# A change to a kernel

A Trainium2 kernel in raw Bass. Each change is traced through the code before it is run; then its result is given, and at the end why.

## The inputs

From the reference program:

~~~python
D_MODEL = 1024
BATCH = 1
SEQ = 512
DEPTH = 2
ROPE_THETA = 10000.0
QBLOCK = 128
NORM_EPS = 1e-6
NEG_INF = -1e30
MLA_HEADS = 8
MLA_Q_LORA = 384
MLA_KV_LORA = 256
MLA_NOPE = 64
MLA_ROPE = 32
MLA_V = 64
SWA_HEADS = 8
SWA_KV_HEADS = 2
SWA_HD = 64
SWA_WINDOW = 128
DIFF_HEADS = 4
DIFF_HD = 64
FOX_HEADS = 8
FOX_HD = 64
FORGET_BIAS_MEAN = 3.0
EVEN_WIDTH = MLA_HEADS * MLA_V + SWA_HEADS * SWA_HD
ODD_WIDTH = DIFF_HEADS * 2 * DIFF_HD + FOX_HEADS * FOX_HD
EVEN_SPLITS = [MLA_Q_LORA, MLA_KV_LORA, MLA_ROPE, SWA_HEADS * SWA_HD,
               SWA_KV_HEADS * SWA_HD, SWA_KV_HEADS * SWA_HD, EVEN_WIDTH]
ODD_SPLITS = [DIFF_HEADS * 2 * DIFF_HD, DIFF_HEADS * 2 * DIFF_HD, DIFF_HEADS * 2 * DIFF_HD,
              FOX_HEADS * FOX_HD, FOX_HEADS * FOX_HD, FOX_HEADS * FOX_HD, FOX_HEADS, ODD_WIDTH]
EVEN_IN = sum(EVEN_SPLITS)
ODD_IN = sum(ODD_SPLITS)
DEPTH_2 = 1
HEAD_DIM = D_MODEL // 16
NSA_HEADS = 6
NSA_KV_GROUPS = 2
CMP_BLOCK = 32
CMP_STRIDE = 16
def setup_inputs(seed=0):
    out = dict(first_inputs(seed))
    for name, value in second_inputs(seed + 1).items():
        if name != "x":
            out[name + "_2"] = value
    return out
def setup_inputs(seed=0):
    import zlib
    import numpy as np
    out = dict(_drawn_inputs(seed))
    spreads = {}
    factors = {'b_ada': 2.783,
     'g_pre': 4.689,
     'g_post': 5.957,
     'ev_q_norm': 8.0,
     'ev_kv_norm': 8.0,
     'ev_sinks': 8.0,
     'od_subln': 8.0,
     'cmp_pos_2': 8.0,
     'w_ck1_2': 4.346,
     'w_ck2_2': 4.326,
     'hg_norm_w_2': 5.814,
     'rel_bias_2': 4.435}
    for name, (base, spread) in spreads.items():
        noise = np.random.default_rng([zlib.crc32(name.encode()), seed]).standard_normal(out[name].shape)
        drawn = base * np.exp(spread * noise) if base else spread * noise
        out[name] = jnp.asarray(drawn.astype(out[name].dtype))
    for name, factor in factors.items():
        out[name] = (out[name] * factor).astype(out[name].dtype)
    return out
~~~

## The kernel

This version passes the check below. Parts that the changes do not touch are left out, as marked.

~~~python
from contextlib import ExitStack
import math
import numpy as np
import concourse.bass as bass
from concourse import mybir
F32 = mybir.dt.float32
ALU = mybir.AluOpType
ACT = mybir.ActivationFunctionType
AX = mybir.AxisListType
P = 128
D = 1024
S = 512
T = S // P
KT = D // P
NEG = -1e30
QL, KVL, RD = 384, 256, 32
NH = 8
MN = 64
MQ = MN + RD
DH = 4
LAM_INIT = 0.8 - 0.6 * math.exp(-0.3 * 1)
EPS = 1e-6
NG, HPG, NSH = 2, 3, 6
CB, CS = 32, 16
NC = (S - CB) // CS + 1
SBH, HGH = 4, 6
ALPHA = 2 ** 0.25
LN_EPS = 1e-5
LOG_FLOOR = float(np.log(np.float32(1e-30)))
CLAMP = 80.0
NLEV = 7
HB = 64
HP = 3
GW = NLEV * HB
ADA = 3 * D
def bucket_onehots():
    dist = np.arange(-511, 513)
    n = np.maximum(dist, 0)
    large = 16 + (np.log(np.maximum(n, 1).astype(np.float32) / np.float32(16))
                  / np.float32(math.log(128 / 16)) * np.float32(16)).astype(np.int32)
    b = np.where(n < 16, n, np.clip(large, 0, 31))
    b = np.where(dist < 0, 32, b)
    fwd = (np.arange(33)[:, None] == b[None, :]).astype(np.float32)
    return np.ascontiguousarray(fwd[:, 1022:382:-1])
def constants():
# ... lines 46 to 60 left out
    for l in range(NLEV - 1):
        h = 1 << l
        lev.append((s // (2 * h) == t // (2 * h)) & (s % (2 * h) < h) & (t % (2 * h) >= h))
    lev.append(s == t)
    c["levels"] = np.concatenate(lev, 1).astype(np.float32)
    end = np.arange(NC) * CS + CB - 1
# ... lines 67 to 70 left out
FILLERS = [
    [(("w", "gate0", 0), [("gate0", 0, i) for i in range(1, T)]),
     (("w", "gate0", 1), [("gate0", 1, i) for i in range(T)])]
    + [(("ada", *chunk_), [(("adag", chunk_[0], chunk_[1] - 4) if chunk_[1] >= 4 else ("adac", *chunk_))])
       for chunk_ in ((0, 4), (1, 0), (0, 5), (1, 1), (1, 4), (1, 2), (1, 5), (1, 3))],
    [(("w", "gate1", 0), [("gate1", 0, i) for i in range(2, T)]),
     (("w", "ff"), [("ff",)]),
     (("w", "fq"), [("fq", m) for m in range(4)]),
     (("w", "fk"), [("fk", m) for m in range(4)]),
     (("w", "fv"), [("fv", i) for i in range(T)]),
     (("w", "gate1", 1), [("gate1", 1, i) for i in range(T)])],
    [(("w", "nz"), [("nz", i) for i in range(1, T)]),
     (("w", "sbqk"), [("sbq", 0), ("sbq", 1), ("sbk", 0), ("sbk", 1)]),
     (("w", "sbvz"), [("sbvz", i) for i in range(T)]),
     (("w", "hf"), [("hf", m) for m in range(3)]),
     (("w", "hz"), [("hz", i) for i in range(T)]),
     (("w", "hq"), [("hq", m) for m in range(3)]),
     (("w", "hi"), [("hi", i) for i in range(T)])],
]
POOL_ADA = [(1, c) for c in range(4)]
HT_FIRST = 6
SPREAD = [[(7, 24), (8, 40)], [(15, 15), (4, 31)], [(21, 68), (4, 14)]]
UNITS = {"adac": 4}
def filler_schedule(L):
    names = [t for _, tiles in FILLERS[L] for t in tiles]
    counts, done = [], []
    for n, steps in SPREAD[L]:
        mine, names = names[:n], names[n:]
        ends, total = [], 0
        for t in mine:
            total += UNITS.get(t[0], KT)
            ends.append((total, t))
        at = 0
        for k in range(1, steps + 1):
            upto = total * k // steps
            counts.append(upto - at)
            done.append([t for e, t in ends if at < e <= upto])
            at = upto
    assert not names
    return counts, done
def pr_plan():
    jobs, chunks = [], []
    def chunk(name, names):
        chunks.append(name)
        jobs.extend(names)
        chunk_end[name] = len(jobs)
    chunk_end = {}
    def transposes(name):
        jobs.extend((name, i) for i in range(T))
    def out_proj(L):
        for k in range(T):
            jobs.extend([("mT", L, k, 0), ("mT", L, k, 1)])
        chunks.append(("wo", L, 0))
        chunks.append(("wo", L, 1))
        for i in range(T):
            for h in range(2):
                jobs.append(("y", L, i, h))
        chunk_end[("wo", L, 0)] = chunk_end[("wo", L, 1)] = len(jobs)
    def fillers(L):
        for name, tiles in FILLERS[L]:
            chunk(name, tiles)
    jobs.append(("cols",))
    for c in range(3):
        chunk(("ada", 0, c), [("adac", 0, c)])
    jobs.extend(("hT", 0, k) for k in range(HT_FIRST))
    chunk(("ada", 0, 3), [("adac", 0, 3)])
    jobs.extend(("hT", 0, k) for k in range(HT_FIRST, KT))
    chunk(("w", "cq"), [("cq", i) for i in range(T)])
    chunk(("w", "ckv"), [("ckv", i) for i in range(T)])
    jobs.append(("relrow", 0))
    jobs.append(("relrow", 1))
    transposes("cqT")
    transposes("ckvT")
    for w, t in (("uq", "mqT"), ("ukv", "mkT")):
        u = []
        for i in range(T + 1):
            if i < T:
                u += [(w, i, 0), (w, i, 1)]
            if i >= 1:
                u += [(t, i - 1, 0), (t, i - 1, 1)]
        chunk(("w", w), u)
    def with_transposes(a, b):
        u = []
        for i in range(T):
            u.append((a, i))
            if i >= 1:
                u.append((b, i - 1))
        return u + [(b, T - 1)]
    chunk(("w", "sq"), with_transposes("sq", "sqT"))
    chunk(("w", "skv"), with_transposes("skv", "skT"))
    jobs.append(("gate0", 0, 0))
    fillers(0)
    out_proj(0)
    jobs.extend(("hT", 1, k) for k in range(KT))
    chunk(("w", "dq"), with_transposes("dq", "dqT"))
    chunk(("w", "dk"), with_transposes("dk", "dkT"))
    chunk(("w", "dv"), [("dv", i) for i in range(T)])
# ... lines 168 to 201 left out
OUT_SPREAD = [8, 4, 4, 8]
RING = 3
WCOLS = KT * 512
SIG_CLAMP = 44.0
NP = 4
HG_EARLY = (78, 84)
LOOK = 2
_CONSTS = ["cos_head", "sin_head", "cos_lat", "sin_lat", "causal", "strict", "window", "ident",
           "levels", "cmp_ok", "onehot_r"]
def two_block_kernel(nc, A, C, out):
    jobs, chunks, chunk_end = pr_plan()
    prn = {name: n for n, name in enumerate(jobs)}
    beside = {t for L in range(3) for _, tiles in FILLERS[L] for t in tiles}
    beside |= {("gate0", 0, 0), ("gate1", 0, 0), ("gate1", 0, 1), ("nz", 0)}
    bank_of, nth, per_bank, turn = [], [], [0] * 8, [0, 0]
# ... lines 217 to 223 left out
    with ExitStack() as ctx:
        def sb(name, shape):
            return ctx.enter_context(nc.sbuf_tensor(name, shape, F32))
        def bank(name):
            return ctx.enter_context(nc.psum_tensor(name, [P, 512], F32))
        def sem(name):
            return ctx.enter_context(nc.semaphore(name))
        PR = [bank(f"PR{i}") for i in range(2)]
        SCB = ctx.enter_context(nc.psum_tensor("SC", [P, 1024], F32))
        PTB = ctx.enter_context(nc.psum_tensor("PT", [P, 1024], F32))
        SC = [SCB[:, 0:512], SCB[:, 512:1024]]
        PT = [PTB[:, 0:512], PTB[:, 512:1024]]
        GB = [v[:, :].rearrange("p (r n) -> p r n", r=2) for v in (SCB, PTB)]
        OB = [bank(f"OB{i}") for i in range(2)]
        JB = PR + SC + PT + OB
        ring = sb("ring", [P, RING, WCOLS])
        x = sb("x", [P, T, D])
        hT = sb("hT", [P, KT, S])
        tok = sb("tok", [P, T, D])
        stage = sb("stage", [P, 3072])
        pts = sb("pts", [P, 2, 512])
        t1 = sb("t1", [P, 512])
        t2 = sb("t2", [P, 512])
        d1 = sb("d1", [P, 512])
        d2 = sb("d2", [P, 512])
        d3 = sb("d3", [P, 512])
        trig = sb("trig", [P, 2 * T * 64])
        cosh_ = trig[:, 0:256].rearrange("p (i d) -> p i d", i=T)
        sinh_ = trig[:, 256:512].rearrange("p (i d) -> p i d", i=T)
        acc = trig[:, 0:384]
        cosl = sb("cosl", [P, T, RD])
        sinl = sb("sinl", [P, T, RD])
        causal = sb("causal", [P, 512])
        window = sb("window", [P, 256])
        ident = sb("ident", [P, P])
        grow = sb("grow", [P, 1024])
        vrows = sb("vrows", [77, P])
        cols = sb("cols", [P, 77])
        cT = cols[:, 0:8]
        bcol = cols[:, 8:40].rearrange("p (l k) -> p l k", l=2)
        gpre = cols[:, 40:56].rearrange("p (l k) -> p l k", l=2)
        qn, kvn, pos2 = cols[:, 56:59], cols[:, 59:61], cols[:, 61:77]
        ones = sb("ones", [P, 1])
        cond = sb("cond", [P, KT])
        modc = sb("modc", [P, 16])
        acol = sb("acol", [P, KT])
        sink = sb("sink", [P, 2, NH])
        ss = sb("ss", [P, 8])
        rv = sb("rv", [P, 8])
        rr = sb("rr", [P, 8])
        rt = sb("rt", [P, 8])
        lamr = sb("lamr", [P, 4, 64])
        lam = sb("lam", [P, 8])
        subln = sb("subln", [P, 2 * MN])
        rsum = sb("rsum", [P, 16, NH])
        nmax = sb("nmax", [P, 16, NH])
        esink = sb("esink", [P, 16, NH])
        fbias = sb("fbias", [NH, 1])
        fr = sb("fr", [P, 16])
# ... lines 283 to 316 left out
        Y = [arena[:, o:o + NLEV * 384].rearrange("p (l m t) -> p l m t", l=NLEV, m=3)
# ... lines 318 to 346 left out
        nfrow = arena[0:NH, 16896:17408]
        pr_done = sem("pr_done")
        pr_free = [sem(f"pr_free{i}") for i in range(8)]
        w_in = [sem(f"w_in{i}") for i in range(RING)]
        v_in = sem("v_in")
        x_in = sem("x_in")
# ... lines 353 to 359 left out
        frow_in = sem("frow_in")
        rel_out = sem("rel_out")
        rel_in = sem("rel_in")
        y_out = sem("y_out")
        act_seq = sem("act_seq")
        dve_seq = sem("dve_seq")
        pool_own = sem("pool_own")
        pool_seq = sem("pool_seq")
        rs_v = sem("rs_v")
        rs_e = sem("rs_e")
        sq_s = sem("sq_s")
        exp_b = sem("exp_b")
        exp_c = sem("exp_c")
        cond_s = sem("cond_s")
        acp_s = sem("acp_s")
        acc_s = sem("acc_s")
        xn_s = sem("xn_s")
        x_s = sem("x_s")
        mod_s = sem("mod_s")
        sil_c = sem("sil_c")
        sil_s = sem("sil_s")
        lam_a = sem("lam_a")
        lam_b = sem("lam_b")
        ff_a = sem("ff_a")
        ff_b = sem("ff_b")
        frow_s = sem("frow_s")
        ybuf_s = sem("ybuf_s")
        mean_s = sem("mean_s")
        blk_s = sem("blk_s")
        ge_a = sem("ge_a")
        ge_b = sem("ge_b")
# ... lines 391 to 430 left out
        def steps(L):
            mine = [v for v, e in enumerate(v_units) if e[0] == L]
            s_all = [s for s, e in enumerate(s_units) if e[0] == L]
            nxt = s_all[0]
            for v in mine:
                need = s_no[v_units[v][3][-1]]
                upto = min(need + LOOK, s_all[-1])
                new = list(range(nxt, upto + 1))
                nxt = max(nxt, upto + 1)
                yield v, v_units[v], new
# ... lines 441 to 466 left out
        def value_blocks(su):
# ... lines 468 to 482 left out
            return [a2["sbv"][:, k, h * 64:h * 64 + 64] for k in range(i + 1)]
        def take(eng, name):
            p = prn[name]
            eng.wait_ge(pr_done, p + 1)
            return JB[bank_of[p]]
        def drained(eng, name):
            p = prn[name]
            for b in range(8):
                got = [q for q in range(max(0, p - 15), p + 1) if bank_of[q] == b]
                if got:
                    eng.wait_ge(pr_free[b], nth[got[-1]])
        def banks_back(eng, name):
            for b in range(2, 8):
                last = [q for q in range(prn[name] + 1) if bank_of[q] == b][-1]
                eng.wait_ge(pr_free[b], nth[last])
        def used(eng, name):
            eng.wait_ge(pr_done, prn[name] + 1)
        OFF1 = {n: o for n, o in zip(("dq", "dk", "dv", "fq", "fk", "fv", "ff", "gate"),
                                     (0, 512, 1024, 1536, 2048, 2560, 3072, 3080))}
        def wsrc(w, c0, n):
            return w[:, c0:c0 + n].rearrange("(k p) n -> p k n", p=P)
        def chunk_parts(name):
            kind = name[0]
            if kind == "ada":
                return KT, 512, [(slice(0, 512), wsrc(A["w_ada"][name[1]], 512 * name[2], 512))]
            if kind == "wo":
                w = {0: A["ev_w_out"][0], 1: A["od_w_out"][0], 2: A["w_out_2"][0]}[name[1]]
                return KT, 512, [(slice(0, 512), wsrc(w, 512 * name[2], 512))]
            n = name[1]
            ev, od, w2 = A["ev_w_in"][0], A["od_w_in"][0], A["w_in_2"][0]
            if n in ("uq", "ukv"):
# ... lines 514 to 518 left out
            if n == "nq":
                w = w2[:, 0:384].rearrange("(k p) (g m d) -> m p k g d", p=P, g=NG, m=3)
                return KT, 384, [((m, g), w[m][:, :, g, :]) for m in range(3) for g in range(NG)]
            at = {"cq": (ev, 0, 384), "ckv": (ev, 384, 288), "sq": (ev, 672, 512), "skv": (ev, 1184, 256),
                  "kvc": (w2, 384, 512), "kw": (w2, 896, 274), "nz": (w2, 1170, 384),
# ... lines 524 to 538 left out
        chunk_no = {c: n for n, c in enumerate(chunks)}
        w_val, w_view, filled = {}, {}, [0] * RING
# ... lines 541 to 545 left out
        def rows(ap, n, at=0):
            return bass.AP(ap.tensor, ap.offset + at, [[0, P], [1, n]])
        scr = nc.dram_tensor("rel_rows", [NSH, P, 640], F32, kind="Internal").ap()
        block = ctx.enter_context(nc.Block())
        @block.sync
        def _(sp):
            for n, c in enumerate(chunks):
                if n >= RING:
                    sp.wait_ge(pr_done, chunk_end[chunks[n - RING]])
                if c == ("w", "gate0", 0):
                    used(sp, ("ukv", T - 1, 1))
# ... lines 557 to 564 left out
                for where, src in chunk_parts(c)[2]:
                    if isinstance(where, tuple):
                        dst = w_view[c][:, :, where[0] * P + where[1] * MN:where[0] * P + where[1] * MN + MN]
                    else:
                        dst = w_view[c][:, :, where]
                    sp.dma_start(dst, src).then_inc(w_in[n % RING], 16)
                if c == ("w", "kvc"):
                    sp.wait_ge(rel_out, 16)
# ... lines 573 to 580 left out
        def _(pe):
            count = [0]
            def begin(name):
                p = prn[name]
                assert p == count[0], (name, p, count[0])
                count[0] += 1
                if nth[p] > 1:
                    pe.wait_ge(pr_free[bank_of[p]], nth[p] - 1)
                return JB[bank_of[p]]
            def weights(c):
                pe.wait_ge(w_in[chunk_no[c] % RING], w_val[c])
                return w_view[c]
            def contract(dst, lhs, rhs, K):
                for k in range(K):
                    mm = pe.matmul(dst, lhs(k), rhs(k), start=(k == 0), stop=(k == K - 1))
                return mm
            def token_major(name, W, i, c0, n, src=hT, K=KT):
                b = begin(name)
                contract(b[:, 0:n], lambda k: src[:, k, i * P:i * P + P], lambda k: W[:, k, c0:c0 + n],
                         K).then_inc(pr_done, 1)
            def feature_major(name, W, c0, m=P):
                b = begin(name)
                contract(b[0:m, :], lambda k: W[:, k, c0:c0 + m], lambda k: hT[:, k, :], KT).then_inc(pr_done, 1)
            def transposes(name, srcs, m=P):
                b = begin(name)
                for j, s in enumerate(srcs):
                    tr = pe.transpose(b[0:m, j * P:j * P + P], s, ident[:, :])
                tr.then_inc(pr_done, 1)
            FEATURE = {"fq": P, "fk": P, "ff": NH, "sbq": P, "sbk": P, "hf": P, "hq": P}
            WIDTH = {"nz": 384, "hi": 384, "hz": 384}
            def tile_matmuls(name):
                kind = name[0]
                W = None if kind == "adac" else weights(chunk_of[name])
                b = begin(name)
                if kind == "adac":
                    n = POOL_ADA.index(name[1:])
                    pe.wait_ge(acp_s, n + 1)
                    for m in range(4):
                        mm = pe.matmul(b[:, m:m + 1], pool_sums[n % 2][:, m * P:m * P + P], ones[:, :],
                                       start=True, stop=True)
                        if m == 3:
                            mm.then_inc(pr_done, 1)
                        yield
                    return
                for k in range(KT):
# ... lines 626 to 636 left out
                    if k == KT - 1:
                        mm.then_inc(pr_done, 1)
                    yield
            def whole_tile(name):
                for _ in tile_matmuls(name):
                    pass
            def make_hT(L, upto=KT, first=0):
                src = x if L == 2 else tok
                for k in range(first, upto):
                    if k == 0:
                        if L == 2:
                            pe.wait_ge(x_s, 2 * T)
                        else:
                            pe.wait_ge(xn_s, T * (L + 1))
                    transposes(("hT", L, k), [src[:, i, k * P:k * P + P] for i in range(T)])
                if upto == KT:
                    drained(pe, ("hT", L, KT - 1))
            def attention(L):
                def values(v):
# ... lines 656 to 664 left out
                    for n, vb in enumerate(blocks):
                        rows_ = blocks_seen(su[2]) if su[0] == "cmp" else P
                        mm = pe.matmul(ob[:, h * w:h * w + w], pts[0:rows_, v % 2, n * P:n * P + P], vb,
                                       start=(n == 0), stop=(n == len(blocks) - 1))
                    mm.then_inc(pv_done, 1)
                first = True
                counts, _ = schedule[L]
                fill = (None for _, tiles in FILLERS[L] for t in tiles for _ in tile_matmuls(t))
                def filler(n):
                    for _ in range(n):
                        next(fill)
                for r, (v, (_, g, j, sus), new) in enumerate(steps(L)):
                    for s in new:
# ... lines 678 to 684 left out
                        q, k, _, _, n = score_operands(s_units[s][2])
                        pe.matmul(SC[s % 2][:, 0:n], q, k, start=True, stop=True).then_inc(s_done, 1)
                    more = counts[r] if r < len(counts) else 0
                    filler(more // 2)
# ... lines 689 to 708 left out
            def output_tile(i):
                for g in range(2):
                    b = begin(("mT", 2, i, g))
                    for j in range(4):
# ... lines 713 to 716 left out
                        if j == 3:
                            tr.then_inc(pr_done, 1)
                        yield
                drained(pe, ("mT", 2, i, 1))
                for h in range(2):
                    W = weights(("wo", 2, h))
                    b = begin(("y", 2, i, h))
                    for k in range(KT):
                        mm = pe.matmul(b[:, :], hT[:, k, i * P:i * P + P], W[:, k, :], start=(k == 0), stop=(k == KT - 1))
                        if k == KT - 1:
                            mm.then_inc(pr_done, 1)
                        yield
            def out_proj(L):
# ... lines 730 to 734 left out
                    for g in range(2):
                        transposes(("mT", L, i, g), [tok[:, i, (4 * g + j) * P:(4 * g + j + 1) * P] for j in range(4)])
                drained(pe, ("mT", L, T - 1, 1))
                W = [weights(("wo", L, h)) for h in range(2)]
                for i in range(T):
                    for h in range(2):
                        token_major(("y", L, i, h), W[h], i, 0, 512)
            pe.wait_ge(v_in, 16 * N_V)
            b = begin(("cols",))
            pe.transpose(b[:, 0:77], vrows[:, :], ident[0:77, 0:77]).then_inc(pr_done, 1)
            pe.wait_ge(pool_seq, 1)
            pe.wait_ge(cond_s, 1)
            for c in range(4):
                if c == 3:
                    make_hT(0, upto=HT_FIRST)
                if c % 2 == 0:
                    W = weights(("ada", 0, c))
                    b = begin(("adac", 0, c))
                    for m in range(4):
                        mm = contract(b[:, m:m + 1], lambda k: W[:, k, m * P:m * P + P],
                                      lambda k: cond[:, k:k + 1], KT)
                else:
                    pe.wait_ge(acc_s, c // 2 + 1)
                    b = begin(("adac", 0, c))
                    for m in range(4):
                        mm = pe.matmul(b[:, m:m + 1], (d1, d2)[c // 2][:, m * P:m * P + P], ones[:, :],
                                       start=True, stop=True)
                mm.then_inc(pr_done, 1)
            make_hT(0, first=HT_FIRST)
            W = weights(("w", "cq"))
            for i in range(T):
                token_major(("cq", i), W, i, 0, 384)
            W = weights(("w", "ckv"))
            for i in range(T):
                token_major(("ckv", i), W, i, 0, 288)
            pe.wait_ge(oh_in, 32)
            pe.wait_ge(pool_seq, 2)
            for r in range(2):
                b = begin(("relrow", r))
                pe.matmul(b[0:NSH, 0:320], tbl, onehot_r[:, 320 * r:320 * r + 320],
                          start=True, stop=True).then_inc(pr_done, 1)
            for i in range(T):
                if i == 0:
# ... lines 778 to 782 left out
            for w, src, K, n, tr_name, tile in (("uq", a0["cqT"], 3, 384, "mqT", qtok),
                                                ("ukv", a0["ckvT"], 2, 512, "mkT", ktok)):
                W = weights(("w", w))
# ... lines 786 to 794 left out
            def roped(name, n, nt, tile):
                W = weights(("w", name[0]))
                for i in range(T + 1):
                    if i < T:
                        token_major((name[0], i), W, i, 0, n)
                    if i >= 1:
                        drained(pe, (name[0], i - 1))
                        transposes((name[1], i - 1), [tile[:, (i - 1) % 2, k * P:k * P + P] for k in range(nt)])
# ... lines 803 to 811 left out
            W = weights(("w", "dv"))
# ... lines 813 to 821 left out
            W = weights(("w", "kvc"))
# ... lines 823 to 826 left out
            W = weights(("w", "kw"))
# ... lines 828 to 830 left out
            W = weights(("w", "nq"))
            for m in range(3):
                feature_major(("nq", m), W, m * P)
            for n, name in (("k", "ckh"), ("v", "cvh")):
                W = weights(("w", f"c{n}1"))
                pe.wait_ge(blk_s, 1 if n == "k" else 2)
                b = begin((name,))
                contract(b[:, 0:NG * NC], lambda k: W[:, k, :], lambda k: blk[n][:, k, :], 16).then_inc(pr_done, 1)
            drained(pe, ("cvh",))
            b = begin(("kcT",))
            pe.matmul(b[0:MN, 0:NG * NC], a2["ck2"], a2["hk"], start=True, stop=True).then_inc(pr_done, 1)
            for g in range(NG):
                b = begin(("vcT", g))
                pe.matmul(b[0:NC, 0:MN], a2["hv"][:, g * NC:g * NC + NC], a2["cv2"],
                          start=True, stop=True).then_inc(pr_done, 1)
            whole_tile(("nz", 0))
            pe.wait_ge(rel_in, 16)
# ... lines 848 to 854 left out
            for c in range(T):
# ... lines 856 to 859 left out
                def level_products(m):
# ... lines 861 to 874 left out
                    for r in range(2):
                        q = slice(MN * r, MN * r + MN)
                        mm = pe.matmul(GB[n % 2][0:HB, r, GW:GW + HB], Y[c % 2][q, NLEV - 1, m, 0:HB],
                                       Y[c % 2][q, NLEV - 1, m, HB:P], start=True, stop=True)
                    mm.then_inc(g_done, 1)
                def outputs(m):
                    n = c * HP + m
# ... lines 882 to 890 left out
                    for r in range(2):
                        h = 2 * m + r
                        mm = pe.matmul(OB[c % 2][:, h * MN:h * MN + MN], att[n % 2][:, r, :],
                                       a2["hi"][:, c, h * MN:h * MN + MN],
                                       start=(c == 0), stop=(c == 0 or r == 1))
                    mm.then_inc(ho_done, 1)
                beside_it = output_tile(c - 1) if c else iter(())
                def feed(k):
                    for _ in range(OUT_SPREAD[k]):
                        next(beside_it, None)
# ... lines 901 to 912 left out
                if c < T - 1:
                    drained(pe, ("kbT", c))
                    b = begin(("st", c))
                    for m in range(3):
                        mm = pe.matmul(b[:, m * P:m * P + P], kbT[:, m * P:m * P + P],
                                       a2["hi"][:, c, m * P:m * P + P], start=True, stop=True)
                    mm.then_inc(pr_done, 1)
            for _ in output_tile(T - 1):
                pass
        @block.scalar
        def _(act):
            seen = Ticks()
            def link(ins):
                n = seen.next("act_seq")
                ins.then_inc(act_seq, 1)
                act.wait_ge(act_seq, n)
            def give(ins, s, value):
                ins.then_inc(s, 1)
                act.wait_ge(s, value)
            def release(ins, name):
                p = prn[name]
                give(ins, pr_free[bank_of[p]], nth[p])
            def hear(s, key):
                act.wait_ge(s, seen.next(key))
            def say(ins, s, key):
                give(ins, s, seen.next(key))
            def copy(dst, src, scale=1.0):
                return act.activation(dst, src, ACT.Copy, scale=scale)
            def rsqrt(n=1):
                hear(rs_v, "rs_v")
                link(act.activation(rr[:, 0:n], rv[:, 0:n], ACT.Ln))
                say(act.activation(rr[:, 0:n], rr[:, 0:n], ACT.Exp, scale=-0.5), rs_e, "rs_e")
            def token_square(name, n):
                b = take(act, name)
                say(act.activation(t1[:, 0:n], b[:, 0:n], ACT.Square, accum_out=ss[:, 0:1]), sq_s, "sq_s")
                rsqrt()
            gates_seen = []
            def exp_neg(name, n):
                t = (t1, t2)[len(gates_seen) % 2][:, 0:n]
                gates_seen.append(name)
                hear(sil_c, "sil_c")
                link(act.activation(t, t, ACT.Exp, scale=-1.0))
                link(act.activation(t, t, ACT.Ln, bias=1.0))
                say(act.activation(t, t, ACT.Exp, scale=-1.0), sil_s, "sil_s")
            def heads(v, j=4):
                return v.rearrange("p (j t) -> p j t", j=j)
            def hT_even(L):
                if L < 2:
                    act.wait_ge(mod_s, L + 1)
                for k in range(0, KT, 2):
                    b = take(act, ("hT", L, k))
                    if L < 2:
                        ins = act.activation(hT[:, k, :], b[:, :], ACT.Identity, scale=acol[:, k:k + 1],
                                             bias=modc[:, k:k + 1])
                    else:
                        ins = copy(hT[:, k, :], b[:, :])
                    release(ins, ("hT", L, k))
# ... lines 970 to 1000 left out
            def forget_tile(m):
                key, u = a2["key"][:, m, :], a2["b"][:, m, :]
                b = take(act, ("hf", m))
                release(copy(a2["hq"][:, m, :], b[:, :]), ("hf", m))
                yield
                for n in range(2):
                    hear(hg_b, "hg_b")
                    if n == 0:
                        link(act.activation(key, key, ACT.Exp))
                    link(act.activation(u, u, ACT.Exp))
                    say(act.activation(u, u, ACT.Ln, bias=1.0), hg_a, "hg_a")
                    yield
            def attention(L):
                pending = []
                def stick_tail():
                    if pending:
                        s = pending.pop()
                        n = score_operands(s_units[s][2])[4]
                        hear(sb_a, "sb_a")
                        give(act.activation(pb[:, s % NP, 0:n], zm[:, s % 2, 0:n], ACT.Exp), p_done, s + 1)
# ... lines 1021 to 1064 left out
            def exponentials(c):
                t = slice(c * P, c * P + P)
                act.wait_ge(y_s, c + 1)
                link(act.activation(Y[c % 2], Y[c % 2], ACT.Exp))
                link(act.activation(kb[c % 2], kb[c % 2], ACT.Exp))
                link(act.activation(qb[c % 2], a2["b"][:, :, t], ACT.Exp))
                if c >= 2:
                    act.wait_ge(pr_free[bank_of[prn["st", c - 2]]], nth[prn["st", c - 2]])
                give(act.activation(dec[c % 2], a2["b"][:, :, c * P + P - 1:c * P + P], ACT.Exp), ye_s, c + 1)
            def output_tile(i):
                drained(act, ("y", 2, i, 1))
                yb = ybuf2[:, i % 2, :]
                say(act.activation(tok[:, i, :], yb, ACT.Copy, accum_out=ss[:, 0:1]), sq_s, "sq_s")
                hear(mean_s, "mean_s")
                say(act.activation(tok[:, i, :], yb, ACT.Square, bias=lam[:, 7:8], accum_out=ss[:, 0:1]), sq_s, "sq_s")
                rsqrt()
            def out_proj(L):
                for i in range(T):
                    b = take(act, ("mT", L, i, 0))
                    release(copy(hT[:, 0:4, i * P:i * P + P], heads(b[:, :])), ("mT", L, i, 0))
                for i in range(T):
                    drained(act, ("y", L, i, 1))
                    say(act.activation(tok[:, i, :], ybuf[:, i % 2, :], ACT.Square,
                                       accum_out=ss[:, 0:1]), sq_s, "sq_s")
                    rsqrt()
                    if L == 0:
                        rsqrt()
            nc.scalar.preload_act_table_set("natural_log_exp_and_others")
            act.dma_start(ident[:, :], C["ident"]).then_inc(v_in, 16)
            at = 0
            for src in (A["c"], A["b_ada"][0:1, 0:2 * D], A["b_ada"][1:2, 0:2 * D], A["g_pre"],
# ... lines 1096 to 1111 left out
            act.dma_start(fbias[:, :], A["od_forget_bias"].rearrange("o h -> h o"),
                          allow_slow_non_contiguous=True).then_inc(c_in, 16)
            rsqrt(T)
            hT_even(0)
# ... lines 1116 to 1220 left out
        def _(pool):
            seen = Ticks()
            def own(ins):
                n = seen.next("pool_own")
                ins.then_inc(pool_own, 1)
                pool.wait_ge(pool_own, n)
            pool.memset(ones[:, :], 1.0).then_inc(pool_seq, 1)
            pool.wait_ge(pool_seq, 1)
            pool.memset(tbl[32:33, :], NEG).then_inc(pool_seq, 1)
            drained(pool, ("ckvT", T - 1))
            for n, (L, c) in enumerate(POOL_ADA):
                W = w_view["ada", L, c]
                pool.wait_ge(w_in[chunk_no["ada", L, c] % RING], w_val["ada", L, c])
                if n == 0:
                    used(pool, ("ukv", T - 1, 1))
# ... lines 1236 to 1246 left out
            def tt(dst, a, b, op):
                return pool.tensor_tensor(dst, a, b, op)
            def halves(v, l, off, ref=False):
                h = 1 << l
                dims = [list(d) for d in v.ap]
                return bass.AP(v.tensor, v.offset + off, [dims[0], dims[1], [2 * h, P // (2 * h)], [0 if ref else 1, h]])
# ... lines 1253 to 1266 left out
            def operands(c):
                t = slice(c * P, c * P + P)
                pool.wait_ge(ye_s, c + 1)
                for l in range(NLEV):
                    h = 1 << l
                    yl = Y[c % 2][:, l, :, :]
                    own(tt(halves(yl, l, 0), halves(yl, l, 0), halves(a2["key"][:, :, t], l, 0), ALU.mult))
                    own(tt(halves(yl, l, h), halves(yl, l, h), halves(a2["hq"][:, :, t], l, h), ALU.mult))
                own(tt(kb[c % 2], kb[c % 2], a2["key"][:, :, t], ALU.mult))
                tt(qb[c % 2], qb[c % 2], a2["hq"][:, :, t], ALU.mult).then_inc(yr_s, 1)
                pool.wait_ge(yr_s, c + 1)
            def output_tile(i):
                pool.wait_ge(ln_s, i + 1)
                if i == 0:
                    pool.wait_ge(ln_in, 32)
                yb = ybuf2[:, i % 2, :]
                own(tt(yb, yb, lng, ALU.mult))
                tt(x[:, i, :], yb, lnb, ALU.add).then_inc(x_s, 1)
                pool.wait_ge(x_s, 2 * T + i + 1)
# ... lines 1286 to 1303 left out
        def _(dve):
            seen = Ticks()
            def link(ins):
                n = seen.next("dve_seq")
                ins.then_inc(dve_seq, 1)
                dve.wait_ge(dve_seq, n)
            def give(ins, s, value):
                ins.then_inc(s, 1)
                dve.wait_ge(s, value)
            def release(ins, name):
                p = prn[name]
                give(ins, pr_free[bank_of[p]], nth[p])
            def hear(s, key):
                dve.wait_ge(s, seen.next(key))
            def say(ins, s, key):
                give(ins, s, seen.next(key))
            def tt(dst, a, b, op):
                return dve.tensor_tensor(dst, a, b, op)
            def ts(dst, a, s1, op0, s2=None, op1=None):
                if op1 is None:
                    return dve.tensor_scalar(dst, a, s1, None, op0)
                return dve.tensor_scalar(dst, a, s1, s2, op0, op1)
            def stt(dst, a, s, b, op0, op1):
                return dve.scalar_tensor_tensor(out=dst, in0=a, scalar=s, in1=b, op0=op0, op1=op1)
            def rsqrt(src, n, width, eps):
                say(ts(rv[:, 0:n], src, 1.0 / width, ALU.mult, eps, ALU.add), rs_v, "rs_v")
                newton(n)
            def newton(n):
                hear(rs_e, "rs_e")
                link(tt(rt[:, 0:n], rr[:, 0:n], rr[:, 0:n], ALU.mult))
                link(tt(rt[:, 0:n], rt[:, 0:n], rv[:, 0:n], ALU.mult))
                link(ts(rt[:, 0:n], rt[:, 0:n], -0.5, ALU.mult, 1.5, ALU.add))
                link(tt(rr[:, 0:n], rr[:, 0:n], rt[:, 0:n], ALU.mult))
            def square_sum(i):
                link(dve.tensor_tensor_reduce(out=tok[:, i, :], in0=x[:, i, :], in1=x[:, i, :], scale=1.0,
                                              scalar=0.0, op0=ALU.mult, op1=ALU.add,
                                              accum_out=lam_ss[:, i:i + 1]))
            def normalise(L):
                rsqrt(lam_ss[:, 0:T], T, D, EPS)
                for i in range(T):
                    say(ts(tok[:, i, :], x[:, i, :], rr[:, i:i + 1], ALU.mult), xn_s, "xn_s")
            def normalise_tile(i):
                rsqrt(lam_ss[:, i:i + 1], 1, D, EPS)
                say(ts(tok[:, i, :], x[:, i, :], rr[:, 0:1], ALU.mult), xn_s, "xn_s")
            def modulation(L, c):
                b = take(dve, ("adac", L, c))
                if c == 0 and L:
                    drained(dve, ("hT", L - 1, KT - 1))
                release(tt(modc[:, 4 * c:4 * c + 4], b[:, 0:4], bcol[:, L, 4 * c:4 * c + 4], ALU.add),
                        ("adac", L, c))
                if c == 3:
                    say(stt(acol[:, :], modc[:, 8:16], 1.0, gpre[:, L, :], ALU.add, ALU.mult), mod_s, "mod_s")
            def hT_odd(L):
                for k in range(1, KT, 2):
                    b = take(dve, ("hT", L, k))
                    if L < 2:
                        ins = ts(hT[:, k, :], b[:, :], acol[:, k:k + 1], ALU.mult, modc[:, k:k + 1], ALU.add)
                    else:
                        ins = dve.tensor_copy(hT[:, k, :], b[:, :])
                    release(ins, ("hT", L, k))
            def rope(dst, src, nh, w, cos, sin):
                h = w // 2
                a = d1[:, 0:nh * w].rearrange("p (n w) -> p n w", n=nh)
                b = d2[:, 0:nh * w].rearrange("p (n w) -> p n w", n=nh)
                link(tt(a, src, spread(cos, nh), ALU.mult))
                link(tt(b[:, :, 0:h], src[:, :, h:w], spread(sin[:, 0:h], nh), ALU.mult))
                link(tt(b[:, :, h:w], src[:, :, 0:h], spread(sin[:, h:w], nh), ALU.mult))
                return a, b
            def norm_tile(name, i, width, dst):
                b = take(dve, name)
                hear(sq_s, "sq_s")
                rsqrt(ss[:, 0:1], 1, width, EPS)
                return b, ts(dst, b[:, 0:width], rr[:, 0:1], ALU.mult)
# ... lines 1377 to 1379 left out
            def sigmoid(name, c0, n):
                b = take(dve, name)
                t = (t1, t2)[len(gates_seen) % 2]
                gates_seen.append(name)
                say(ts(t[:, 0:n], b[:, c0:c0 + n], -SIG_CLAMP, ALU.max), sil_c, "sil_c")
                return b, t
            def silu(name, c0, n, dst):
                b, t = sigmoid(name, c0, n)
                late.append((name, dst, b[:, c0:c0 + n], t[:, 0:n]))
            def finish_gates():
                for name, dst, z, t in late:
                    hear(sil_s, "sil_s")
                    release(tt(dst, z, t, ALU.mult), name)
                late.clear()
# ... lines 1394 to 1514 left out
                def stick_tail():
                    if pending:
                        s = pending.pop()
                        n = score_operands(s_units[s][2])[4]
                        z, l = zm[:, s % 2, 0:n], (t1, t2)[s % 2][:, 0:n]
                        hear(sb_l, "sb_l")
                        link(stt(d1[:, 0:n], z, 0.0, l, ALU.max, ALU.add))
                        link(dve.tensor_tensor_scan(d2[:, 0:n][:, ::-1], d1[:, 0:n][:, ::-1],
                                                    d1[:, 0:n][:, ::-1], 0.0, ALU.add, ALU.bypass))
                        say(stt(z, d2[:, 0:n], -1.0, z, ALU.mult, ALU.add), sb_a, "sb_a")
# ... lines 1525 to 1571 left out
            def out_proj(L):
                for i in range(T):
                    b = take(dve, ("mT", L, i, 1))
                    release(dve.tensor_copy(hT[:, 4:8, i * P:i * P + P], b[:, :].rearrange("p (j t) -> p j t", j=4)),
                            ("mT", L, i, 1))
                for i in range(T):
# ... lines 1578 to 1582 left out
                        release(ins, ("y", L, i, h))
                    hear(sq_s, "sq_s")
                    rsqrt(ss[:, 0:1], 1, D, EPS)
                    link(stt(yb, yb, rr[:, 0:1], grows[L][:, :], ALU.mult, ALU.mult))
                    say(tt(x[:, i, :], x[:, i, :], yb, ALU.add), x_s, "x_s")
                    if L == 0:
                        square_sum(i)
                        normalise_tile(i)
            b = take(dve, ("cols",))
            release(dve.tensor_copy(cols[:, :], b[:, 0:77]), ("cols",))
            say(ts(cond[:, :], cT[:, :], -CLAMP, ALU.max), exp_b, "exp_b")
            hear(exp_c, "exp_c")
            link(ts(cond[:, :], cond[:, :], 1.0, ALU.add))
            link(dve.reciprocal(cond[:, :], cond[:, :]))
            say(tt(cond[:, :], cT[:, :], cond[:, :], ALU.mult), cond_s, "cond_s")
            def matvec(c):
                W, t = w_view["ada", 0, c], (d1, d2)[c // 2][:, :]
                dve.wait_ge(w_in[chunk_no["ada", 0, c] % RING], w_val["ada", 0, c])
                link(ts(t, W[:, 0, :], cond[:, 0:1], ALU.mult))
                for k in range(1, KT):
                    ins = stt(t, W[:, k, :], cond[:, k:k + 1], t, ALU.mult, ALU.add)
                    if k < KT - 1:
                        link(ins)
                say(ins, acc_s, "acc_s")
            matvec(1)
            dve.wait_ge(x_in, 16)
            for i in range(T):
                square_sum(i)
            normalise(0)
            modulation(0, 0)
            modulation(0, 1)
            matvec(3)
            modulation(0, 2)
            modulation(0, 3)
            dve.wait_ge(c_in, 16 * N_C)
            link(ts(sink[:, 1, :], sink[:, 0, :], -1.0, ALU.mult))
            for n in range(2):
                ins = dve.tensor_tensor_reduce(out=lamr[:, 2 * n, :], in0=lamr[:, 2 * n, :], in1=lamr[:, 2 * n + 1, :],
                                               scale=1.0, scalar=0.0, op0=ALU.mult, op1=ALU.add,
                                               accum_out=lam[:, n:n + 1])
                if n == 0:
                    link(ins)
                else:
                    say(ins, lam_a, "lam_a")
            link(ts(subln[:, :], subln[:, :], 1.0 - LAM_INIT, ALU.mult))
            hT_odd(0)
            for i in range(T):
                _, ins = norm_tile(("cq", i), i, QL, cqn[:, i, :])
                release(ins, ("cq", i))
# ... lines 1632 to 1698 left out
            def blocks(n):
                for g in range(NG):
                    src = kvC[n][:, g, 0:S]
                    src = bass.AP(src.tensor, src.offset, [list(src.ap[0]), [2, 16], [CS, NC]])
                    ins = tt(blk[n][:, :, g * NC:g * NC + NC], src, widen(pos2, NC), ALU.add)
                    if g == 0:
                        link(ins)
                say(ins, blk_s, "blk_s")
# ... lines 1707 to 1739 left out
            def output_tile(i):
                yb = ybuf2[:, i % 2, :]
                hear(sq_s, "sq_s")
                say(ts(lam[:, 7:8], ss[:, 0:1], -1.0 / D, ALU.mult), mean_s, "mean_s")
                hear(sq_s, "sq_s")
                rsqrt(ss[:, 0:1], 1, D, LN_EPS)
                give(ts(yb, yb, lam[:, 7:8], ALU.add, rr[:, 0:1], ALU.mult), ln_s, i + 1)
            def mixed_half(i):
                b = take(dve, ("mT", 2, i, 1))
                release(dve.tensor_copy(hT[:, 4:8, i * P:i * P + P], b[:, :].rearrange("p (j t) -> p j t", j=4)),
                        ("mT", 2, i, 1))
            def residual_half(i, h):
                w = slice(512 * h, 512 * h + 512)
                if i >= 2 and h == 0:
                    dve.wait_ge(x_s, 2 * T + i - 1)
                b = take(dve, ("y", 2, i, h))
                release(stt(ybuf2[:, i % 2, w], x[:, i, w], ALPHA, b[:, :], ALU.mult, ALU.add), ("y", 2, i, h))
# ... lines 1757 to 1811 left out
    def __init__(self):
        self.n = {}
    def next(self, key):
        self.n[key] = self.n.get(key, 0) + 1
        return self.n[key]
def spread(v, n):
    dims = [list(d) for d in v.ap]
    return bass.AP(v.tensor, v.offset, [dims[0], [0, n]] + dims[1:])
def widen(v, n):
    return bass.AP(v.tensor, v.offset, [list(d) for d in v.ap] + [[0, n]])
def blocks_seen(i):
    return ((i + 1) * P - CB) // CS + 1
def transposed_shape(su):
    kind, _, i = su
    if kind == "cmp":
        return blocks_seen(i), P
    if kind == "swa":
        return P, P * (2 if i else 1)
    return P, P * (i + 1)
N_V = 8
N_C = 10
N_L2 = 4
def kernel(**inputs):
# ... lines 1835 to 1838 left out
    for name, a in inputs.items():
        a = np.ascontiguousarray(a)
        arrays[f"in_{name}"] = a
        A[name] = nc.dram_tensor(f"in_{name}", a.shape, mybir.dt.from_np(a.dtype), kind="ExternalInput").ap()
    for name, a in constants().items():
        arrays[f"const_{name}"] = a
        C[name] = nc.dram_tensor(f"const_{name}", a.shape, F32, kind="ExternalInput").ap()
    out = nc.dram_tensor("out_0", (1, S, D), F32, kind="ExternalOutput").ap()
# ... lines 1847 to 1850 left out
~~~

## The check

Each version is built for the chip and then run in the instruction-level simulator with its race detector on. The run must end, and the outputs must be finite and agree with the reference within bounds. A version can fail by a data race, a semaphore race, a deadlock, NaN or inf, wrong values, a read of memory that it has not written, or a refusal by the build. The simulator fills memory that was never written with NaN and refuses most reads of bytes that still belong to an earlier tile.

## Change 1, to the kernel above

~~~diff
--- before.py
+++ after.py
@@ -88,7 +88,8 @@
      (("w", "hi"), [("hi", i) for i in range(T)])],
 ]
 POOL_ADA = [(1, c) for c in range(4)]
-HT_FIRST = 6
+HT_FIRST = 4
+STRIPS = 4
 SPREAD = [[(7, 24), (8, 40)], [(15, 15), (4, 31)], [(21, 68), (4, 14)]]
 UNITS = {"adac": 4}
 def filler_schedule(L):
@@ -130,10 +131,11 @@
         for name, tiles in FILLERS[L]:
             chunk(name, tiles)
     jobs.append(("cols",))
-    for c in range(3):
-        chunk(("ada", 0, c), [("adac", 0, c)])
-    jobs.extend(("hT", 0, k) for k in range(HT_FIRST))
-    chunk(("ada", 0, 3), [("adac", 0, 3)])
+    for c in range(4):
+        if c == 3:
+            jobs.extend(("hT", 0, k) for k in range(HT_FIRST))
+        chunk(("ada", 0, c), [("adas", 0, c)])
+        jobs.append(("adac", 0, c))
     jobs.extend(("hT", 0, k) for k in range(HT_FIRST, KT))
     chunk(("w", "cq"), [("cq", i) for i in range(T)])
     chunk(("w", "ckv"), [("ckv", i) for i in range(T)])
@@ -264,6 +266,7 @@
         gpre = cols[:, 40:56].rearrange("p (l k) -> p l k", l=2)
         qn, kvn, pos2 = cols[:, 56:59], cols[:, 59:61], cols[:, 61:77]
         ones = sb("ones", [P, 1])
+        pick = sb("pick", [P, 1])
         cond = sb("cond", [P, KT])
         modc = sb("modc", [P, 16])
         acol = sb("acol", [P, KT])
@@ -372,7 +375,6 @@
         exp_c = sem("exp_c")
         cond_s = sem("cond_s")
         acp_s = sem("acp_s")
-        acc_s = sem("acc_s")
         xn_s = sem("xn_s")
         x_s = sem("x_s")
         mod_s = sem("mod_s")
@@ -495,6 +497,9 @@
             for b in range(2, 8):
                 last = [q for q in range(prn[name] + 1) if bank_of[q] == b][-1]
                 eng.wait_ge(pr_free[b], nth[last])
+        def freed(eng, name):
+            p = prn[name]
+            eng.wait_ge(pr_free[bank_of[p]], nth[p])
         def used(eng, name):
             eng.wait_ge(pr_done, prn[name] + 1)
         OFF1 = {n: o for n, o in zip(("dq", "dk", "dv", "fq", "fk", "fv", "ff", "gate"),
@@ -747,18 +752,19 @@
             for c in range(4):
                 if c == 3:
                     make_hT(0, upto=HT_FIRST)
-                if c % 2 == 0:
-                    W = weights(("ada", 0, c))
-                    b = begin(("adac", 0, c))
-                    for m in range(4):
-                        mm = contract(b[:, m:m + 1], lambda k: W[:, k, m * P:m * P + P],
-                                      lambda k: cond[:, k:k + 1], KT)
-                else:
-                    pe.wait_ge(acc_s, c // 2 + 1)
-                    b = begin(("adac", 0, c))
-                    for m in range(4):
-                        mm = pe.matmul(b[:, m:m + 1], (d1, d2)[c // 2][:, m * P:m * P + P], ones[:, :],
-                                       start=True, stop=True)
+                W = weights(("ada", 0, c))
+                b = begin(("adas", 0, c))
+                w = P // STRIPS
+                for k in range(KT):
+                    j = k % STRIPS
+                    mm = pe.matmul(b[w * j:w * j + w, :], cond[:, k:k + 1].to_broadcast([P, w]), W[:, k, :],
+                                   start=(k < STRIPS), stop=(k >= KT - STRIPS))
+                mm.then_inc(pr_done, 1)
+                freed(pe, ("adas", 0, c))
+                b = begin(("adac", 0, c))
+                for m in range(4):
+                    mm = pe.matmul(b[:, m:m + 1], (d1, d2)[c % 2][:, m * P:m * P + P], pick[:, :],
+                                   start=True, stop=True)
                 mm.then_inc(pr_done, 1)
             make_hT(0, first=HT_FIRST)
             W = weights(("w", "cq"))
@@ -1595,24 +1601,23 @@
             link(ts(cond[:, :], cond[:, :], 1.0, ALU.add))
             link(dve.reciprocal(cond[:, :], cond[:, :]))
             say(tt(cond[:, :], cT[:, :], cond[:, :], ALU.mult), cond_s, "cond_s")
-            def matvec(c):
-                W, t = w_view["ada", 0, c], (d1, d2)[c // 2][:, :]
-                dve.wait_ge(w_in[chunk_no["ada", 0, c] % RING], w_val["ada", 0, c])
-                link(ts(t, W[:, 0, :], cond[:, 0:1], ALU.mult))
-                for k in range(1, KT):
-                    ins = stt(t, W[:, k, :], cond[:, k:k + 1], t, ALU.mult, ALU.add)
-                    if k < KT - 1:
-                        link(ins)
-                say(ins, acc_s, "acc_s")
-            matvec(1)
+            link(dve.tensor_reduce(pick[:, :], ident[:, ::P // STRIPS], AX.X, ALU.add))
+            def strip_sums(c):
+                b = take(dve, ("adas", 0, c))
+                release(dve.tensor_copy((d1, d2)[c % 2][:, :], b[:, :]), ("adas", 0, c))
+            strip_sums(0)
             dve.wait_ge(x_in, 16)
-            for i in range(T):
-                square_sum(i)
+            square_sum(0)
+            square_sum(1)
+            strip_sums(1)
+            modulation(0, 0)
+            square_sum(2)
+            square_sum(3)
+            strip_sums(2)
+            modulation(0, 1)
             normalise(0)
-            modulation(0, 0)
-            modulation(0, 1)
-            matvec(3)
             modulation(0, 2)
+            strip_sums(3)
             modulation(0, 3)
             dve.wait_ge(c_in, 16 * N_C)
             link(ts(sink[:, 1, :], sink[:, 0, :], -1.0, ALU.mult))
~~~

### Trace

1. The diff, hunk by hunk.
 - `HT_FIRST` goes from 6 to 4, and `STRIPS = 4` is new.
 - In `pr_plan`, each of the first four ada chunks becomes two jobs, `("adas",0,c)` (ends the chunk) and `("adac",0,c)`. The first four hT jobs come before chunk 3.
 - New SBUF `pick` [128,1]; the semaphore `acc_s` is removed.
 - New helper `freed(eng, name)`, a wait on one job's release.
 - PE: eight matmuls per chunk into four 32-partition strips of one bank, then four one-column matmuls over `(d1, d2)[c % 2]` with `pick`.
 - DVE: `matvec` is removed. A `tensor_reduce` builds `pick`, `strip_sums(c)` copies a bank to d1/d2, and the calls are reordered.

2. Job order against PE order. Plan: cols, adas0, adac0, adas1, adac1, adas2, adac2, hT0..3, adas3, adac3, hT4..7, cq. PE: cols; c = 0, 1, 2 each do `begin(("adas", 0, c))` then `begin(("adac", 0, c))`; c = 3 first runs `make_hT(0, upto=HT_FIRST)`, then the two; then `make_hT(0, first=HT_FIRST)`. Numbers 0, 1..6, 7..10, 11, 12, 13..16 agree, so `assert p == count[0]` holds. The only `k == 0` trip, with its `xn_s` wait, is in the first call; the drain at `upto == KT` is in the second.

3. Weight ring. Chunks 0, 1, 2 take slots 0, 1, 2. Chunk 3 reuses slot 0 after `pr_done` reaches `chunk_end` of chunk 0, which is 2: cols and adas0 done. The last reader of slot 0 is now the adas0 matmuls on PE; DVE no longer reads W. adac0 reads only d1 and `pick`. Could cq, in slot 1, overwrite W of chunk 1 early? It waits for `chunk_end` = 4, the completion of adas1. Matmuls complete in program order, so the increment on the last one covers all eight. Closed.

4. Strip matmuls. w = 32. For k = 0: out `b[0:32, :]`, stationary cond column 0 repeated 32 times, moving `W[:, 0, :]` of 512 columns, start true. k = 3: `b[96:128, :]`, start true. k = 4: `b[0:32, :]`, start false, stop true. k = 7: `b[96:128, :]`, stop true. Each strip sums k = j and k = j + 4.
 Four groups are open at once in one bank. Does a later start erase an earlier strip's bits? The Trainium skill's PSUM page says that the clear covers the bank times the 32-partition quadrants written, and that groups in different quadrants are independent. Each strip is exactly one quadrant, so k = 4 accumulates onto k = 0's product.

5. Can these matmuls collide in the bank? All contract over 128 partitions starting at 0, so they occupy the same row range and differ only in column tile. The Trainium skill's PSUM page allows different column tiles to access one bank at the same time and forbids it only for different row tiles. Output starts 0, 32, 64, 96 are the column-tile starts the TensorE page lists, and 512 fp32 is one bank. The stationary has 32 columns with step 0, a free-dimension step, so dim 0 remains the partitions. How the builder treats a zero step there, and whether it picks the column tile from the output unaided, is not printed; nothing shown forbids it.

6. `pick`. `ident[:, ::32]` gives columns 0, 32, 64, 96; the sum over the free axis is 1 at partitions 0, 32, 64, 96 and 0 elsewhere. The product of `d1[:, 128m:128m+128]` transposed with `pick` adds one row per strip: all eight k terms, each once. The four strips cover 128 partitions, all written, so no unwritten row meets a zero weight and yields NaN. The result is element 128m + p on partition p, column m, the layout `modulation` reads as `b[:, 0:4]`.
 Who orders ident before the reduce? Its DMA increments `v_in`; PE waits `16 * N_V` before cols; DVE took cols earlier. `link` waits for the reduce itself, and PE reads `pick` only after `freed(pe, ("adas", 0, 0))`, met by a later DVE instruction. The positional order of axis and op in `tensor_reduce` cannot be checked from printed code.

7. d1 and d2. adas0 done, `strip_sums(0)` takes it, copies PSUM to d1, and `release` increments that bank's `pr_free`. PE's `freed` waits exactly `nth[p]`, so adac0 reads a finished d1 and PE does not write the bank during the DVE read.
 Overwrites: `strip_sums(2)` writes d1. Before it on DVE is `modulation(0, 0)`, whose `take` waits for adac0. `strip_sums(3)` writes d2 after `modulation(0, 1)` took adac1. Later `rope` writes of d1 and d2 follow `modulation(0, 2)` and `modulation(0, 3)`. Every reuse has its wait.

8. Does the new DVE order lock against PE?
 - DVE: strip 0, x_in, squares 0 and 1, strip 1, mod 0, squares 2 and 3, strip 2, mod 1, normalise, mod 2, strip 3, mod 3.
 - PE: adas0, wait strip 0, adac0, adas1, wait strip 1, adac1, adas2, wait strip 2, adac2, hT0 needing `xn_s` = 4.
 Strip 1 needs adas1, which follows adac0 and needs no modulation. Strip 2 needs adas2, behind adac1, released by strip 1. Normalise needs ACT's `rsqrt(T)`, unchanged and before `hT_even`. Mod 2 needs adac2, issued before hT0. Strip 3 needs adas3, behind hT0..3.
 
9. Banks for hT0..3 and after. Bank assignment is left out (lines 217 to 223). With the eight-bank rotation the `[0] * 8` lists suggest: cols 0, adas0 1, adac0 2, adas1 3, adac1 4, adas2 5, adac2 6, hT0..3 in 7, 0, 1, 2, adas3 3, adac3 4. hT1 needs cols, hT2 adas0, hT3 adac0, adas3 adas1 and adac3 adac1 released: all before normalise ends. hT6 in bank 7 needs hT0 released by ACT after `mod_s`, which follows adac3. No cycle. `mod_s` still comes after all four modulations.

10. Later phase. Four more jobs move the rotation by four banks; `drained`, `banks_back` and `begin` compute banks from the plan, so they follow. The printed `acc_s` users are both gone. PE's `w` was already bound in that function by `for w, src, K, n, tr_name, tile`. `ones` still serves the POOL_ADA jobs. `pick` adds four bytes per partition.

11. Weighing. No certain fault was found. The riskiest new access is the interleaved accumulation of four strips in one bank, closed by quadrant-wise clearing, then the alternate d1/d2, closed by `modulation(0, 0)` before `strip_sums(2)` and `modulation(0, 1)` before `strip_sums(3)`. What remains is a builder refusal over the broadcast stationary or the strip at partition 96. The forecast is a pass.

Verdict before the run: it passes the check (chance of passing: 82 in 100).

### Result

The version passed the check.

## Why change 1 passed

A near version read memory that it had not written, or went out of bounds:

~~~text
RuntimeError: Attempt to read data for sbuf tensor rt (id: 35) accessed memory that's uninitialized
~~~

From that version to this one:

~~~diff
--- before.py
+++ after.py
@@ -376,5 +376,4 @@
         cond_s = sem("cond_s")
         acp_s = sem("acp_s")
-        acc_s = sem("acc_s")
         xn_s = sem("xn_s")
         x_s = sem("x_s")
@@ -499,4 +498,7 @@
                 last = [q for q in range(prn[name] + 1) if bank_of[q] == b][-1]
                 eng.wait_ge(pr_free[b], nth[last])
+        def freed(eng, name):
+            p = prn[name]
+            eng.wait_ge(pr_free[bank_of[p]], nth[p])
         def used(eng, name):
             eng.wait_ge(pr_done, prn[name] + 1)
@@ -759,5 +761,5 @@
                                    start=(k < STRIPS), stop=(k >= KT - STRIPS))
                 mm.then_inc(pr_done, 1)
-                pe.wait_ge(acc_s, c + 1)
+                freed(pe, ("adas", 0, c))
                 b = begin(("adac", 0, c))
                 for m in range(4):
@@ -1604,5 +1606,4 @@
                 b = take(dve, ("adas", 0, c))
                 release(dve.tensor_copy((d1, d2)[c % 2][:, :], b[:, :]), ("adas", 0, c))
-                say(ts(rt[:, 7:8], rt[:, 7:8], 1.0, ALU.mult), acc_s, "acc_s")
             strip_sums(0)
             dve.wait_ge(x_in, 16)
~~~

The easiest place to break is the handoff of the strip sums. PE must not read `(d1, d2)[c % 2]` for `("adac", 0, c)` before DVE has copied the bank of `("adas", 0, c)` there. `freed(pe, ("adas", 0, c))` waits for `pr_free[bank_of[p]]` at `nth[p]`, the increment that `release` attaches to that very `tensor_copy`. The copy's completion is therefore the signal.

The near version signalled with `acc_s`, carried by an extra instruction, `ts(rt[:, 7:8], rt[:, 7:8], 1.0, ALU.mult)`. Its first run is `strip_sums(0)`, before any `rsqrt` on DVE. The printed writer of `rt` is `newton`, which fills `rt[:, 0:n]`; the first call, in `normalise(0)`, comes later and has n = 4. So column 7 held nothing, and the message names `rt`. The deciding rule is the checker's, as the message shows for this DVE instruction: no read of unwritten bytes.

The accumulation also holds. Four groups share a bank, but each strip fills one 32-partition quadrant, and the Trainium skill's PSUM page states that `first_mm` clears per bank and quadrant. Reuse of d1 and d2 is ordered by `modulation(0, 0)` before `strip_sums(2)` and `modulation(0, 1)` before `strip_sums(3)`. The simulator pass does not settle how a chip treats the repeated column of `to_broadcast`: not run.

The trace in hindsight. The forecast was right. Step 7 decided it: it tied `freed` to the increment on the copy and named the `take` before each reuse of d1 and d2. Step 4 closed the accumulation. 

Step 9, and step 10 with its shift by four banks, assumed the bank rotation, whose lines 217 to 223 are left out. The pass settles that the build takes the broadcast stationary, the strip at partition 96 and the argument order of `tensor_reduce`. The new DVE instructions read only `ident` and the bank of `("adas", 0, c)`, and steps 6 and 7 covered both.

To carry over. When a handoff between engines gets a new signal, check which instruction carries the increment: one already producing the data needs no further operand, while an added DVE carrier like this `ts` must read only bytes written before its first run.
